# A change to a kernel

A Trainium2 kernel in Tile. Each change is traced through the code before it is run; then its result is given, and at the end why.

## The inputs

From the reference program:

~~~python
D_MODEL = 1024
BATCH = 1
SEQ = 1024
DEPTH = 2
N_MIXERS = 2
N_ATTN_LAYERS = (DEPTH + 1) // 2
N_HGRN_LAYERS = DEPTH // 2
ATTN_HEAD_DIM = 64
ATTN_HEADS = D_MODEL // ATTN_HEAD_DIM
DILATED_PATTERNS = ((128, 1), (512, 4), (2048, 16))
N_GROUPS = len(DILATED_PATTERNS)
ROPE_THETA = 10000.0
HGRN_EXPAND = 128
HGRN_HEADS = D_MODEL // HGRN_EXPAND
HGRN_DK = HGRN_EXPAND
HGRN_DV = D_MODEL // HGRN_HEADS
HGRN_CHUNK = 64
D_FF = 4 * D_MODEL
LN_EPS = 1e-5
RMS_EPS = 1e-6
DEEPNORM_ALPHA = (2 * DEPTH) ** 0.25
DEEPNORM_BETA = (8 * DEPTH) ** -0.25
kernel_name = 'hybrid_dilated_attn_hgrn2_deepnorm'
F32 = jnp.float32
_drawn_inputs = setup_inputs
def setup_inputs(seed: int = 0) -> dict:
    key = jax.random.key(seed)
    ks = jax.random.split(key, 13)
    d_attn_in = N_GROUPS * 3 * ATTN_HEADS * ATTN_HEAD_DIM
    d_attn_out = ATTN_HEADS * ATTN_HEAD_DIM
    d_hgrn_in = 2 * HGRN_HEADS * HGRN_DK + HGRN_HEADS * HGRN_DV
    d_hgrn_out = HGRN_HEADS * HGRN_DV
    nrm = lambda k, shape, scale: jax.random.normal(k, shape, F32) * scale
    return {
        'x': nrm(ks[0], (BATCH, SEQ, D_MODEL), 1.0),
        'attn_w_in': nrm(ks[1], (N_ATTN_LAYERS, D_MODEL, d_attn_in), D_MODEL ** -0.5),
        'attn_w_out': nrm(ks[2], (N_ATTN_LAYERS, d_attn_out, D_MODEL), d_attn_out ** -0.5 * DEEPNORM_BETA),
        'hgrn_w_in': nrm(ks[3], (N_HGRN_LAYERS, D_MODEL, d_hgrn_in), D_MODEL ** -0.5),
        'hgrn_w_out': nrm(ks[4], (N_HGRN_LAYERS, d_hgrn_out, D_MODEL), d_hgrn_out ** -0.5 * DEEPNORM_BETA),
        'hgrn_norm_g': 1.0 + nrm(ks[5], (N_HGRN_LAYERS, d_hgrn_out), 0.02),
        'lb_logits': nrm(ks[6], (DEPTH, HGRN_HEADS * HGRN_DK), 0.1),
        'ln_mix_g': 1.0 + nrm(ks[7], (DEPTH, D_MODEL), 0.02),
        'ln_mix_b': nrm(ks[8], (DEPTH, D_MODEL), 0.02),
        'ln_ffn_g': 1.0 + nrm(ks[9], (DEPTH, D_MODEL), 0.02),
        'ln_ffn_b': nrm(ks[10], (DEPTH, D_MODEL), 0.02),
        'ffn_w_up': nrm(ks[11], (DEPTH, D_MODEL, D_FF), D_MODEL ** -0.5),
        'ffn_w_down': nrm(ks[12], (DEPTH, D_FF, D_MODEL), D_FF ** -0.5 * DEEPNORM_BETA),
    }
def setup_inputs(seed=0):
    import zlib
    import numpy as np
    out = dict(_drawn_inputs(seed))
    spreads = {}
    factors = {'hgrn_norm_g': 60.239, 'lb_logits': 8.0}
    for name, (base, spread) in spreads.items():
        noise = np.random.default_rng([zlib.crc32(name.encode()), seed]).standard_normal(out[name].shape)
        drawn = base * np.exp(spread * noise) if base else spread * noise
        out[name] = __import__('jax').numpy.asarray(drawn.astype(out[name].dtype))
    for name, factor in factors.items():
        out[name] = (out[name] * factor).astype(out[name].dtype)
    return out
~~~

## The kernel

This version passes the check below. Parts that the changes do not touch are left out, as marked.

~~~python
import math
from contextlib import ExitStack
import concourse.bass as bass
import concourse.tile as tile
from concourse import mybir
from concourse.masks import make_identity
from concourse._compat import with_exitstack
F32 = mybir.dt.float32
F32R = mybir.dt.float32r
U8 = mybir.dt.uint8
AF = mybir.ActivationFunctionType
ALU = mybir.AluOpType
AX = mybir.AxisListType
P = 128
D = 1024
S = 1024
NK = D // P
HD = 64
NPAIR = 8
DIL = (1, 4, 8)
GORD = (2, 1, 0)
NG = 3
FF = 4096
NFF = FF // P
ALPHA = 4 ** 0.25
LN_EPS = 1e-5
RMS_EPS = 1e-6
CH = 64
NCH = S // CH
NSLOT = 49
NPRE = 2
PREA = 3
SPILL = (6, 5)
NKA = (6, 7)
EARLY = (2, 0)
NAHEAD = 8
NSTAY = 4
LATE = (2, 2, 2, 1)
LOADUP = 6
SPLITUP = 3
SPLITAH = 5
HOLD = 5
LOADDN = 8
SPLITDN = 2
SPLIT3 = 4
SHIFT = 4
AHEADDN = 4
LOADW = 8
SPLITW = 5
KEEP = (9, 11, 13, 15, 17, 19, 23)
NMIX = 7
VISITS = {(2, 1): ((3, 8), (10, 13), (15, 18)), (0, 2): ((3, 6), (8, 11), (13, 18)),
          (1, 0): ((3, 6), (8, 11), (12, 15), (17, 20))}
VISITS_END = {(2, 1): ((3, 7), (10, 13), (14, 17)), (0, 2): ((5, 8), (9, 12), (13, 18)),
              (1, 0): ((6, 9), (10, 12), (13, 15), (16, 18))}
ROPE = {(2, 1): (((-5, -3, -2, -1), (4, 7, 7, 8)), ((-2, 0, 1, 2), (5, 8, 9, 9))),
        (0, 2): (((-5, -3, -2, -1), (4, 7, 8, 8)), ((-2, 0, 1, 2), (5, 10, 11, 11))),
        (1, 0): (((-5, -3, -2, -1), (4, 8, 8, 8)), ((-2, 0, 1, 2), (5, 10, 11, 11)))}
ROPE_END = {(0, 2): (((-3, -1, 0, 0), (3, 4, 5, 5)), ((-1, 1, 2, 3), (4, 7, 8, 9))),
            (1, 0): (((-4, -2, -2, -1), (3, 5, 6, 6)), ((-1, 3, 4, 4), (4, 7, 8, 9)))}
MIXING = (3, 4, 7, 8, 9, 11, 12)
MIXING_LATE = (4, 5, 11, 12, 13, 14, 15)
MIXING_HELD = (7, 8, 11, 12, 13, 14, 15)
MIXING_END = (3, 4, 5, 6, 7, 8, 9)
MIXED = (14, 17)
# ... lines 66 to 90 left out
):
    nc = tc.nc
    cp = ctx.enter_context(tc.tile_pool(name="cp", bufs=1))
    up = ctx.enter_context(tc.tile_pool(name="up", bufs=NSLOT))
    wp = ctx.enter_context(tc.tile_pool(name="wp", bufs=4))
    sp = ctx.enter_context(tc.tile_pool(name="sp", bufs=4))
    ps = ctx.enter_context(tc.tile_pool(name="ps", bufs=1, space=bass.MemoryType.PSUM))
    dp = ctx.enter_context(tc.tile_pool(name="dp", bufs=1, space=bass.MemoryType.DRAM))
    def U(name, dt=F32):
        return up.tile([P, 1024], dt, name=name, tag="u")
    def bank(tag, name):
        return ps.tile([P, 512], F32, name=name, tag=tag, bufs={"mm": 3, "s": 2, "pt": 2, "o": 1}[tag])
    def small(shape, name, bufs=4, dt=F32):
        return sp.tile(shape, dt, name=name, tag=name, bufs=bufs)
    act = nc.scalar.activation
    class in_order:
        def __init__(self, engines, loose=()):
            self.engines, self.loose = engines, loose
        def __enter__(self):
            self.first = len(nc.cur_bb.bb.instructions)
        def __exit__(self, *_):
            before = {}
            for i in list(nc.cur_bb.bb.instructions)[self.first:]:
                if i.engine in self.engines and i.name not in self.loose:
                    if i.engine in before:
                        tc.add_manual_dep(i, before[i.engine], mybir.DependencyInfo(
                            mybir.DependencyClass.NoSync, mybir.DependencyReason.DATA), reason="in_order")
                    before[i.engine] = i.name
    nc.scalar.preload_act_table_set("natural_log_exp_and_others")
    ident = cp.tile([P, P], F32, name="ident")
    make_identity(nc, ident)
    eps_ln = cp.tile([P, 1], F32, name="eps_ln")
    nc.gpsimd.memset(eps_ln, LN_EPS)
    eps_rms = cp.tile([P, 1], F32, name="eps_rms")
    nc.gpsimd.memset(eps_rms, RMS_EPS)
    one = cp.tile([P, 1], F32, name="one")
    nc.gpsimd.memset(one, 1.0)
    def split(raw, hi, lo):
        act(hi, raw, AF.Copy)
        nc.vector.tensor_sub(lo, raw, hi.bitcast(F32))
    def w_load(ap, name):
        raw = U(name + "r")
        nc.sync.dma_start(raw, ap)
        hi = U(name + "h", F32R)
        lo = U(name + "l", F32R)
        split(raw, hi, lo)
        return hi, lo
    class XT:
        def __init__(self, name):
            self.hi = [U(name + "h", F32R) for _ in range(NK // 2)]
            self.lo = [U(name + "l", F32R) for _ in range(NK // 2)]
        def h(self, k, c=slice(0, 512)):
            return self.hi[k // 2][:, (k % 2) * 512 + c.start:(k % 2) * 512 + c.stop]
        def l(self, k, c=slice(0, 512)):
            return self.lo[k // 2][:, (k % 2) * 512 + c.start:(k % 2) * 512 + c.stop]
    def new_xT(half, name):
        return XT(name)
    def proj(w, xs):
        wh = w[0].rearrange("p (k c) -> p k c", c=P)
        wl = w[1].rearrange("p (k c) -> p k c", c=P)
        o = bank("mm", "pmm")
        for k in range(NK):
            nc.tensor.matmul(o, wh[:, k], xs.h(k), start=k == 0, stop=False)
            nc.tensor.matmul(o, wh[:, k], xs.l(k), start=False, stop=False)
            nc.tensor.matmul(o, wl[:, k], xs.h(k), start=False, stop=k == NK - 1)
        return o
    def rows(ps_t, a, w, t, dm, ks, start, stop):
        n = len(ks)
        for i, k in enumerate(ks):
            ah, al = a[k]
            wh, wl = w[k][:2]
            c = slice(dm * 512, dm * 512 + 512)
            nc.tensor.matmul(ps_t, ah(t), wh[:, c], start=start and i == 0, stop=False)
            nc.tensor.matmul(ps_t, ah(t), wl[:, c], start=False, stop=False)
            nc.tensor.matmul(ps_t, al(t), wh[:, c], start=False, stop=stop and i == n - 1)
    def bcast_rows(ap, name):
        t = U(name)
        nc.sync.dma_start(t, ap.rearrange("(o d) -> o d", o=1).broadcast_to([P, D]))
        return t
    def ln_math(z, gB, bB, store=None):
        st = small([P, 2, 6], "lnst")
# ... lines 172 to 192 left out
    def z_tr(z):
        out_ = []
        for j in range(2):
            pt = bank("pt", "lnpt")
            for i in range(4):
                k = j * 4 + i
                nc.tensor.transpose(pt[:, i * P:(i + 1) * P], z[:, k * P:(k + 1) * P], ident)
            out_.append(pt)
        return out_
    def put(his, los, src, c, eng=None):
        src = src.rearrange("p (k c) -> p k c", c=P)
        for i in range(2):
            hi = his[i].rearrange("p (k c) -> p k c", c=512)[:, :, c]
            lo = los[i].rearrange("p (k c) -> p k c", c=512)[:, :, c]
            act(hi, src[:, 2 * i:2 * i + 2], AF.Copy)
            (eng or nc.vector).tensor_sub(lo, src[:, 2 * i:2 * i + 2], hi.bitcast(F32))
    def ln_tr(t, z, xs):
        x_ = xs[t // 4]
        c = slice((t % 4) * P, (t % 4) * P + P)
        for j, pt in enumerate(z_tr(z)):
            put(x_.hi[2 * j:2 * j + 2], x_.lo[2 * j:2 * j + 2], pt, c)
    class Fast:
        def __init__(self, name):
            self.name, self.parts, self.raw, self.seen = name, {}, {}, []
        def tiles(self, n):
            if n not in self.parts:
                self.parts[n] = ([U(f"{self.name}{n}h", F32R) for _ in range(2)],
                                 [U(f"{self.name}{n}l", F32R) for _ in range(2)])
            return self.parts[n]
        def h(self, n, k):
            return self.parts[n][0][k // 2][:, (k % 2) * 512:(k % 2) * 512 + 512]
        def l(self, n, k):
            return self.parts[n][1][k // 2][:, (k % 2) * 512:(k % 2) * 512 + 512]
        def keep(self, n, t):
            if (n, t % 4 // 2) not in self.raw:
                self.raw[n, t % 4 // 2] = U(f"{self.name}{n}r")
            return self.raw[n, t % 4 // 2][:, (t % 2) * 512:(t % 2) * 512 + 512]
        def add(self, t, z):
# ... lines 231 to 235 left out
            def scratch(n):
                return wp.tile([P, 512], F32, name=f"fs{n}", tag="p" if n % 2 else "pts")
            def put_(n, src, eng=None):
                put(*self.tiles(n), src, c, eng)
            if half == 0:
# ... lines 241 to 268 left out
            put_("T4", t4)
    def parts_of(src, name):
        t = U(name, F32R)
        split(src, t[:, 0:512], t[:, 512:1024])
        return t
    def attention(pre):
# ... lines 275 to 280 left out
        def block(u, t):
            pr, g = units[u]
            return (g * 3 + t) * NPAIR + pr
        pairs = [[(block(u, 1), block(u, 0)) if kind == "qk" else (block(u + 1, 2), block(u, 2))
                  for kind, u in items] for items in groups]
        ORDERS = ((2, 1, 6, 7, 4, 5, 3), (3, 5, 1, 6, 7, 4, 2))
        seq = [(gi, i, j) for gi in range(len(groups)) for i in ORDERS[gi % 2] for j in range(len(groups[gi]))]
        begin_of = [min(n for n, q in enumerate(seq) if q[0] == gi) for gi in range(len(groups))] + [len(seq)]
        L, R = slice(0, 512), slice(512, 1024)
        xtd = dp.tile([7, 2, P, 2048], F32, name="xtd")
        opT, xr, xc = {}, {}, {}
        def load_x(b):
            half, k0 = int(b[1]) - 1, (int(b[0]) - 1) * 2048
            xr[b] = [U("x" + b) for _ in range(2)]
            for q in range(2):
                nc.sync.dma_start(xr[b][q], xT[half, :, k0 + q * 1024:k0 + (q + 1) * 1024])
        def combine_x(name, x, y, eng):
            xc[name] = [U("x" + name) for _ in range(2)]
            for q in range(2):
                eng.tensor_sub(xc[name][q], x[q], y[q])
        def make_T(i):
# ... lines 302 to 313 left out
            for q in range(2):
# ... lines 315 to 317 left out
                else:
                    split(src[q], hi[q], lo[q])
            return hi, lo
        def keep_T(m):
            for n, part in enumerate(opT[m]):
                for q in range(2):
                    nc.sync.dma_start(xtd[ORDERS[0][m] - 1, n][:, q * 1024:(q + 1) * 1024], part[q].bitcast(F32))
        def get_T(m, n):
# ... lines 326 to 328 left out
            if m < 7:
                if m not in opT:
                    opT[m] = make_T(i)
                return
            if m % 7 == 0 or m == 8:
                opT[m] = opT[m - 1 if m % 7 == 0 else 5]
                return
# ... lines 336 to 341 left out
        def load_w(n):
            if n >= len(seq):
                return
            gi, i, j = seq[n]
            for half in {1: (0,), 2: (0,), 6: (0, 1), 7: (0, 1), 3: (0, 1), 5: (1,), 4: (1,)}[i]:
                if (gi, j, half) not in raw:
                    raw[gi, j, half] = U("w" + "ab"[half])
                    nc.sync.dma_start(raw[gi, j, half], w_attn[pairs[gi][j][half]])
        comb = {}
        def split_w_(n):
# ... lines 352 to 354 left out
            v = nc.vector
            a = [raw[gi, j, half][:, c] if (gi, j, half) in raw else None for half in (0, 1) for c in (L, R)]
            back = gi % 2
            if i == 3 and back:
# ... lines 359 to 372 left out
        def sums(gi, j, a):
            v = nc.vector
            if (gi, j) not in comb:
                t = U("wc")
                comb[gi, j] = t[:, L], t[:, R]
                v.tensor_add(t[:, L], a[2], a[3])
                if gi % 2:
                    return
            s1, s2 = comb[gi, j]
            v.tensor_sub(s2, s1, a[0])
        def back_first(n):
            return n < len(seq) and seq[n][1] == 3 and seq[n][0] % 2
        def sums_ahead(n):
            for k in (n, n + 2):
                if back_first(k):
                    gi, _, j = seq[k]
                    sums(gi, j, [raw[gi, j, half][:, c] for half in (0, 1) for c in (L, R)])
        def high_w(n):
            if n not in srcs:
                return
            src = srcs.pop(n)
            t = H[n] = U("H", F32R)
            act(t[:, L], src, AF.Copy)
            loose.add(nc.cur_bb.bb.instructions[-1].name)
            lows[n] = src
        srcs, lows, loose = {}, {}, set()
        def low_w(n):
            if n in lows:
                v = nc.vector
                v.tensor_sub(H[n][:, R], lows.pop(n), H[n][:, L].bitcast(F32))
        mask = cp.tile([P, 384], F32, name="mask")
        sel = cp.tile([P, NG * P], F32R, name="bsel")
        frow = U("frow", F32R)
        mdram = dp.tile([NPAIR, NG, 2, 2, S], F32, name="mdram")
        def constants():
            nc.sync.dma_start(cosT, cos_t)
            nc.sync.dma_start(sinT, sin_t)
            nc.sync.dma_start(mask, masks)
            selw = wp.tile([P, 512], F32, name="selw", tag="p")[:, :NG * P]
            nc.sync.dma_start(selw, bsel)
            act(sel, selw, AF.Copy)
            nc.gpsimd.memset(frow.bitcast(F32), 0.0)
        def nat(ap, g):
            d = DIL[g]
            return ap if d == 1 else ap.rearrange("p (n r) -> p n r", r=d)
        def cls(tl, g):
            d = DIL[g]
            return tl if d == 1 else tl.rearrange("p (r n) -> p n r", r=d)
        class Inner:
            def __init__(self, u, hold):
                self.pr, self.g = units[u]
                self.u, self.hold = u, hold
                self.chunks = [tuple(range(8))] if self.g == 2 else [(0, 1, 2, 3), (4, 5, 6, 7)]
                self.at_, self.p, self.pt, self.s = {}, {}, {}, {}
                self.sS = small([P, 2, 2, 8], "stats", 4)
            def prev(self, b):
                return (self.g == 0 and b > 0) or (self.g == 1 and b % 2 == 1)
            def halves(self, c):
                bl = self.chunks[c]
                return bl[:len(bl) // 2], bl[len(bl) // 2:]
            def banks(self, c):
                bl = self.chunks[c]
                if self.g == 2:
                    return [bl[k:k + 2] for k in range(0, 8, 2)]
                if self.g == 1:
                    return [(bl[0], bl[2]), (bl[1],), (bl[3],)]
                return [(b,) for b in bl]
            def qk(self, c):
                qT, kT = res[self.u, 0], res[self.u, 1]
                for half, bl in enumerate(self.halves(c)):
                    sb = [bank("pt" if half else "s", "s") for _ in range(2)]
                    o = 0
                    for b in bl:
                        n = 256 if self.prev(b) else 128
                        k0 = (b - 1 if self.prev(b) else b) * P
                        for h in range(2):
                            nc.tensor.matmul(sb[h][:, o:o + n], qT[h * HD:(h + 1) * HD, b * P:(b + 1) * P],
                                             kT[h * HD:(h + 1) * HD, k0:k0 + n], start=True, stop=True,
                                             skip_group_check=True)
                        self.s[b] = [t[:, o:o + n] for t in sb]
                        o += n
                for bl in self.banks(c):
                    t = wp.tile([P, 512], F32, name="p", tag="p")
                    for k, b in enumerate(bl):
                        w = 512 if self.prev(b) else 256
                        self.p[b] = t[:, k * 256:k * 256 + w].rearrange("p (h n) -> p h n", h=2)
                    self.at_[bl] = t
            def soft(self, c, step):
                for b in self.chunks[c][2 * step:2 * step + 2]:
                    prev = self.prev(b)
                    m = mask[:, 0:256] if prev else (mask[:, 256:384] if self.g == 2 else mask[:, 128:256])
                    p, sb = self.p.pop(b), self.s.pop(b)
                    for h in range(2):
                        nc.vector.tensor_tensor_reduce(p[:, h], sb[h], m, -0.125, 3.0e38, op0=ALU.add, op1=ALU.min,
                                                       accum_out=self.sS[:, 0, h, b:b + 1])
                    for h in range(2):
                        act(p[:, h], p[:, h], AF.Exp, bias=self.sS[:, 0, h, b:b + 1], scale=-1.0,
                            accum_out=self.sS[:, 1, h, b:b + 1])
            def ptr(self, c, other=False):
                kept = None
                for k, bl in enumerate(self.banks(c)):
                    p = self.at_.pop(bl)
                    w = 512 if len(bl) == 2 or self.prev(bl[0]) else 256
                    pt = bank("pt" if k in ((1, 2) if other else (2, 3)) else "s", "ppt")
                    for o in range(0, w, P):
                        nc.tensor.transpose(pt[:, o:o + P], p[:, o:o + P], ident)
                    if self.hold:
                        if k % 2 == 0:
                            kept = U("ptk")
                        t = kept[:, k % 2 * 512:k % 2 * 512 + 512]
                    else:
                        t = wp.tile([P, 512], F32, name="pts", tag="pts")
                    act(t[:, :w], pt[:, :w], AF.Copy)
                    for i, b in enumerate(bl):
                        self.pt[b] = t[:, i * 256:]
            def vtrans(self, j, where="o"):
                if j == 0:
                    self.vn = U("vn")
                vT = ep[self.u, "v"]
                pt = bank(where, "vpt")
                for i in range(4):
                    b = j * 4 + i
                    nc.tensor.transpose(pt[:, i * P:(i + 1) * P], vT[:, b * P:(b + 1) * P], ident)
                act(self.vn[:, j * 512:(j + 1) * 512], pt, AF.Copy)
                if j:
                    del ep[self.u, "v"]
            def pv(self, c):
                g, d = self.g, DIL[self.g]
                if ogs[self.pr][g] is None:
                    ogs[self.pr][g] = U("og")
                og = ogs[self.pr][g]
                for b in (4, 5, 6, 7, 0, 1, 2, 3) if g == 2 else self.chunks[c]:
                    if b % 4 == 0:
                        o = bank("pt" if g == 2 and b else "o", "o")
                    t = self.pt.pop(b)
                    nb = 2 if self.prev(b) else 1
                    for i in range(nb):
                        kb = b - nb + 1 + i
                        for h in range(2):
                            nc.tensor.matmul(o[h * HD:(h + 1) * HD, (b % 4) * P:(b % 4 + 1) * P],
                                             self.vn[:, kb * P + h * HD:kb * P + (h + 1) * HD],
                                             t[:, (h * nb + i) * P:(h * nb + i + 1) * P],
                                             start=i == 0, stop=i == nb - 1, skip_group_check=True)
                    if b % 4 == 3:
                        hb = b // 4
                        if d == 1:
                            act(og[:, hb * 512:(hb + 1) * 512], o, AF.Copy)
                        else:
                            r = d // 2
                            act(og.rearrange("p (n r) -> p r n", r=d)[:, hb * r:(hb + 1) * r, :],
                                o.rearrange("p (r n) -> p r n", r=r), AF.Copy)
            def stats(self):
                pt = bank("o", "mpt")
                nc.tensor.transpose(pt[:32, 0:P], self.sS.rearrange("p w a b -> p (w a b)"), ident)
                self.sr = small([32, P], "sr", 2)
                act(self.sr, pt[:32, 0:P], AF.Copy)
            def stats_out(self):
                nc.gpsimd.dma_start(mdram[self.pr, self.g].rearrange("w h (b q) -> (w h b) q", q=P), self.sr)
        def stats_in(pr, g):
            ml_, md, d = ml[pr], mdram[pr, g], DIL[g]
            if d == 1:
                nc.gpsimd.dma_start(ml_[:, :, 0, :], md.rearrange("w h (i n) -> (h i) w n", n=P))
                return
            for w in range(2):
                for h in range(2):
                    nc.gpsimd.dma_start(
                        ml_[8 * h:8 * h + 8, w, g, :].rearrange("i (r n) -> i r n", r=d),
                        md[w, h].rearrange("(r i n) -> i r n", r=d, i=8))
        def combine(pr, ml, frow):
            def cv(tl, g):
                d = DIL[g]
                return tl if d == 1 else tl.rearrange("p (r n) -> p n r", r=d)
            m = ml[:, 0]
            l = ml[:, 1]
            v = nc.vector
            mn = small([16, P], "mn", 1)
            v.tensor_tensor(nat(mn, 1), nat(m[:, 0], 1), cv(m[:, 1], 1), op=ALU.min)
            v.tensor_tensor(nat(mn, 2), nat(mn, 2), cv(m[:, 2], 2), op=ALU.min)
            for g in range(NG):
                v.tensor_sub(cv(m[:, g], g), nat(mn, g), cv(m[:, g], g))
            yield
            act(m, m, AF.Exp)
            yield
            v.tensor_mul(l, l, m)
# ... lines 557 to 565 left out
            yield
            act(fh, l, AF.Copy)
            yield
            v.tensor_sub(fl, l, fh.bitcast(F32))
            for i, f in enumerate((fh, fl)):
                yield
                for g in range(NG):
                    r = 4 * g + 2 * i
                    nc.gpsimd.dma_start(frow[r:r + 2, :].bitcast(F32).rearrange("h (i t) -> h i t", t=P),
                                      f[:, g, :].bitcast(F32))
        def combine_mul(pr, og, hb, frow):
            c = slice(hb * 512, hb * 512 + 512)
            acc = og[0]
            for g in GORD:
                fb = bank("s", "fb")
                nc.tensor.matmul(fb, sel[:, g * P:(g + 1) * P], frow[:, c], start=True, stop=True)
                nc.vector.tensor_mul(og[g][:, c], og[g][:, c], fb)
                if g != GORD[-1]:
                    yield
            nc.vector.tensor_add(og[2][:, c], og[2][:, c], og[1][:, c])
            nc.vector.tensor_add(acc[:, c], acc[:, c], og[2][:, c])
            yield
            if hb:
                if pr < SPILL[0]:
                    nc.gpsimd.dma_start(ond[0, pr], acc)
                    oN.append(ond[0, pr])
                else:
# ... lines 593 to 596 left out
        def at(slot, f, first=False):
            fill.setdefault(slot, []).insert(0 if first else len(fill.get(slot, [])), f)
        ep, acc, part = {}, {}, {}
        ml, ogs = {}, {}
        def half_of(tile, h, d):
            if d == 1:
                return tile[:, h * 512:h * 512 + 512]
            n = 512 // d
            return tile.rearrange("p (r n) -> p n r", r=d)[:, h * n:(h + 1) * n, :]
        def product(n):
# ... lines 607 to 609 left out
            if begin:
                acc[j] = bank("mm", "pmm")
            o, w = acc[j], H.pop(n)
            hi, lo = opT[m_of(n)]
            for k in range(4):
                wh, wl = w[:, k * P:(k + 1) * P], w[:, 512 + k * P:512 + (k + 1) * P]
                c = slice(k % 2 * 512, k % 2 * 512 + 512)
                nc.tensor.matmul(o, wh, hi[k // 2][:, c], start=begin and k == 0, stop=False, skip_group_check=True)
                nc.tensor.matmul(o, wh, lo[k // 2][:, c], start=False, stop=False, skip_group_check=True)
                nc.tensor.matmul(o, wl, hi[k // 2][:, c], start=False, stop=end and k == 3, skip_group_check=True)
            v = nc.vector
            kind, u = groups[gi][j]
# ... lines 622 to 677 left out
        def m_of(n):
            return seq[n][0] * 7 + ORDERS[seq[n][0] % 2].index(seq[n][1])
        rots = {}
        def rope(u, t, step):
            e, v = ep[u, "qk"[t]], nc.vector
            if step == 0:
# ... lines 684 to 700 left out
        def visit_a(u, c):
            while pend:
                pend.pop(0)()
            inner[u].qk(c)
        def visit_b(u, c, halves):
            w = inner[u]
            for k, (q, h) in enumerate(halves):
                unit(q).vtrans(h, "s" if k else "o")
            w.ptr(c, len(halves) > 1)
            if c == len(w.chunks) - 1:
                w.stats()
            if not w.hold:
                pend.append(lambda: w.pv(c))
        def unit(u):
            pr = units[u][0]
            if pr not in ml:
                ml[pr] = small([16, 2, NG, P], "ml", 1)
                ogs[pr] = [None] * NG
            if u not in inner:
                inner[u] = Inner(u, u >= len(units) - 4)
            return inner[u]
        def begin_mix(pr):
            if pr == NPAIR - 1:
                frows[pr] = U("frow", F32R)
                nc.gpsimd.memset(frows[pr].bitcast(F32), 0.0)
            steps = combine(pr, ml[pr], frows.get(pr, frow))
            muls[pr] = [lambda: next(steps, None)] * NMIX
            for hb in range(2):
                m_ = combine_mul(pr, ogs[pr], hb, frows.get(pr, frow))
                muls[pr] += [lambda m_=m_: next(m_, None)] * 3
                tails[pr, hb] = lambda m_=m_: next(m_, None)
# ... lines 732 to 846 left out
        def __init__(self, w_dram, name, mixer):
            self.w_dram, self.name, self.mixer = w_dram, name, mixer
            self.w, self.raw, self.xo = {}, {}, [None, None]
        def load_w(self, k):
            raw = U("wor")
            self.w[k] = (U("woh", F32R), U("wol", F32R), raw)
            self.split_w(k, 0)
# ... lines 854 to 859 left out
            def steps():
                for k in range(PREA):
                    raw = self.w[k][2]
                    hi, lo = U("woh", F32R), U("wol", F32R)
                    self.w[k] = hi, lo, raw
                    split(raw[:, :512], hi[:, :512], lo[:, :512])
                    yield
                    self.split_k(k, 0)
                    yield
            return steps()
        def split_w(self, k, dm):
            hi, lo, raw = self.w[k]
            c = slice(dm * 512, dm * 512 + 512)
            nc.sync.dma_start(raw[:, c], self.w_dram[k][:, c])
            split(raw[:, c], hi[:, c], lo[:, c])
            if dm == 1:
                self.w[k] = (hi, lo)
        def load(self, k, oN, h):
            if k >= SPILL[self.mixer]:
                self.raw[k] = oN[k]
                return
            self.raw[k] = U("onr")
            c = slice(h * 512, h * 512 + 512)
            nc.sync.dma_start(self.raw[k][:, c], oN[k][:, c])
        def split_k(self, k, h):
            if self.xo[h] is None:
                self.xo[h] = new_xT(h, self.name + "o")
            split(self.raw[k][:, h * 512:(h + 1) * 512], self.xo[h].h(k), self.xo[h].l(k))
        def pre(self, oN):
            for k in range(NPRE):
                self.load(k, oN, 0)
                self.load_w(k)
            for k in range(NPRE):
                self.split_k(k, 0)
# ... lines 894 to 910 left out
        def load_z(t):
            while len(z) <= min(t, 7):
                zt = U("z")
                nc.sync.dma_start(zt, resid(len(z)))
                z.append(zt)
# ... lines 916 to 920 left out
        def tick():
            count[0] += 1
            while fill and count[1] * ticks < count[0] * total:
                for f in fill.pop(0):
                    f()
                count[1] += 1
        def stage_a(tiles, ks):
            os = [bank("mm", "pmm") for _ in tiles]
            for k in ks:
                for (t, dm), o in zip(tiles, os):
                    rows(o, a, w, t, dm, (k,), k == ks[0], k == ks[-1])
                    tick()
            for (t, dm), o in zip(tiles, os):
                c = slice(dm * 512, dm * 512 + 512)
                nc.vector.scalar_tensor_tensor(z[t][:, c], z[t][:, c], ALPHA, o, op0=ALU.mult, op1=ALU.add)
                parts[t, dm] = ks
        ahead = [k for k in range(NK)]
        def second(n):
            for _ in range(n):
                if ahead and len(oN) > ahead[0]:
                    k = ahead.pop(0)
                    pr.load(k, oN, 1)
                    split_k(k, 1)
# ... lines 944 to 973 left out
        def tr(t):
            xn.add(t, z[t])
# ... lines 976 to 1008 left out
    def ffn(li, xf, late, res, gB_ap, bB_ap, last, pre=None):
        hd = hds[li]
        SRC = ("A11", "A12", "S4", "A22", "S1", "S2", "S3")
        NB = ("11", "21", "22", "T4", "T1", "T2", "T3")
        NP = NFF // 2
        v = nc.vector
        L, R = slice(0, 512), slice(512, 1024)
# ... lines 1016 to 1019 left out
        st = [{} for _ in range(NP)]
        def key(p, half, i):
            return p, half, p < NAHEAD and i < 3
        def load_up(n):
# ... lines 1024 to 1035 left out
        def split_up(n):
# ... lines 1037 to 1046 left out
            if i in (6, 7):
                c1 = wp.tile([P, 512], F32, name="wc1", tag="p")
                c2 = wp.tile([P, 512], F32, name="wc2", tag="pts")
# ... lines 1050 to 1057 left out
            high_up(p, i, a22 if i == 4 else comb[p][i])
        def high_up(p, i, src):
            t = H[p, i] = U("H", F32R)
            act(t[:, L], src, AF.Copy)
            lows.append((t, src))
        lows = []
        def low_up():
            while lows:
                t, src = lows.pop(0)
                v.tensor_sub(t[:, R], src, t[:, L].bitcast(F32))
        def pair_tile(p, name):
            if name not in st[p]:
                st[p][name] = U("up" + name)
            return st[p][name][:, L], st[p][name][:, R]
        def acc(p, i):
            n = "A" if i < 3 else "B" if i in (6, 7) else "D" if i == 4 else "C"
            if n not in st[p]:
                even = ("mm", "mm", "mm")
                odd = ("s", "s", "o")
                tags = odd if p % 2 else even
                st[p][n] = bank("mm" if p < NAHEAD and n == "A" else tags["ABCD".index(n) % 3], "pup")
            return st[p][n]
        def store(p, n, ap):
            nc.sync.dma_start(hd[SRC.index(n), p], ap)
        def square(p, n, c):
            act(c, c, AF.Relu)
            act(c, c, AF.Square)
            if n:
                store(p, n, c)
# ... lines 1087 to 1129 left out
        sums = []
        def sum_up(n):
            for f, o_, a_, b_, p, name in [sums.pop(0) for _ in range(min(n, len(sums)))]:
                f(o_, a_, b_)
                store(p, name, o_)
        ORD = (1, 6, 7, 5, 4, 2)
        PASS = ((0, 1), (2,), (3,))
# ... lines 1137 to 1139 left out
        def held(n, j):
            if (n, j // 2) not in hold:
                hold[n, j // 2] = U("hold")
            return hold[n, j // 2][:, (j % 2) * 512:(j % 2) * 512 + 512]
# ... lines 1144 to 1175 left out
        def split_down(n):
            if n >= len(steps):
                return
            if n in ops:
                return
            first = len(nc.cur_bb.bb.instructions)
            split_step(n)
            if n - HOLD in begun:
                for i in list(nc.cur_bb.bb.instructions)[first:]:
                    tc.add_manual_dep(i, begun[n - HOLD], mybir.DependencyInfo(
                        mybir.DependencyClass.NoSync, mybir.DependencyReason.DATA), reason="hold")
        def split_step(n):
            i, j, qs = steps[n]
            t, r = rows_.pop(n)
            if i == 3:
                S_ = wp.tile([P, 512], F32R, name="d3s", tag="pts")
# ... lines 1192 to 1199 left out
            S_ = parts_of(t, "dS")
# ... lines 1201 to 1233 left out
        z, sb, norm, todo = {}, {}, {}, []
        def piece(n, q):
            if (n, q // 2) not in sb:
                sb[n, q // 2] = U("sb" + n)
            return sb[n, q // 2][:, (q % 2) * 512:(q % 2) * 512 + 512]
        def residual(q0):
            for t in range(q0, q0 + 4):
                z[t] = U("z")
                nc.sync.dma_start(z[t], res[t * P:(t + 1) * P, :])
        def mix(t, c, other):
            v.scalar_tensor_tensor(z[t][:, c], z[t][:, c], ALPHA, other, op0=ALU.mult, op1=ALU.add)
        def plus(t, c, o):
            v.tensor_add(z[t][:, c], o, z[t][:, c])
        xn = [None, None]
        def tr(t):
            if xn[t // 4] is None:
                xn[t // 4] = new_xT(t // 4, f"f{li}n")
            ln_tr(t, z[t], xn)
        def norm_of(t):
            if last:
                ln_math(z[t], norm["g"], norm["b"], out[t * P:(t + 1) * P, :])
                return
            ln_math(z[t], norm["g"], norm["b"])
            nc.sync.dma_start(x3d[t * P:(t + 1) * P, :], z[t])
        def finish(t):
            norm_of(t)
            if not last:
                tr(t)
# ... lines 1262 to 1365 left out
    def hgrn_consts():
        lg = cp.tile([P, 2, 8], F32, name="lg")
        nc.sync.dma_start(lg, lb_logits)
        cc = {}
        def c8(name):
            cc[name] = cp.tile([P, 8], F32, name="hc_" + name)
            return cc[name]
# ... lines 1373 to 1375 left out
        e = cp.tile([P, 2, 8], F32, name="hc_e")
# ... lines 1377 to 1388 left out
        v.tensor_scalar(oml, lb, -1.0, 1.0, op0=ALU.mult, op1=ALU.add)
        def safe_ln(src, name):
            t = c8(name)
            v.tensor_scalar(t, src, 1e-18, None, op0=ALU.max)
            act(t, t, AF.Ln)
            return t
        def cut(t, src, name):
            m = c8(name)
            v.tensor_scalar(m, src, 0.0, None, op0=ALU.is_gt)
            v.tensor_mul(t, t, m)
            v.tensor_scalar(m, m, -1.0, 1e30, op0=ALU.add, op1=ALU.mult)
            v.tensor_add(t, t, m)
        A = safe_ln(lb, "A")
        cut(A, lb, "Am")
        C = safe_ln(oml, "C")
# ... lines 1404 to 1414 left out
        CA = c8("CA")
        v.tensor_sub(CA, C, A)
        g = cp.tile([P, 8], F32, name="hg")
        nc.sync.dma_start(g, hgrn_g)
        cm = cp.tile([P, 512], U8, name="cm")
        cmf = wp.tile([P, 512], F32, name="cmf", tag="p")
# ... lines 1421 to 1424 left out
        def __init__(self):
            self.order = [(hd, t) for hd in range(8) for t in (1, 0, 2)]
            self.loaded = {}
        def prefetch(self, i):
            if i < len(self.order) and i not in self.loaded:
                hd, t = self.order[i]
                self.loaded[i] = w_load(w_hgrn[t * 8 + hd], "w")
    def hgrn(xs, late, consts, pre, gw):
# ... lines 1433 to 1439 left out
        def head_pieces(hd, kd, kd2, qd, vT, dec, oNt):
            st = {}
            def trans(src, name):
                d = U(name)
                for j in range(2):
                    pt = bank("pt", "hpt")
                    for i in range(4):
                        b = j * 4 + i
                        nc.tensor.transpose(pt[:, i * P:(i + 1) * P], src[:, b * P:(b + 1) * P], ident)
                    act(d[:, j * 512:(j + 1) * 512], pt, AF.Copy)
                st[name] = d
            def amat(j):
                s = bank("s", "as")
                for i in range(4):
                    t = j * 4 + i
                    nc.tensor.matmul(s[:, i * P:(i + 1) * P], kd[:, t * P:(t + 1) * P], qd[:, t * P:(t + 1) * P],
                                     start=True, stop=True, skip_group_check=True)
                nc.vector.copy_predicated(aTs[j], cm, s)
# ... lines 1458 to 1475 left out
            def state(c):
                return st["S"][c // 8][:, (c % 8) * P:(c % 8 + 1) * P]
            def omats():
                os = [bank("o", "ho"), bank("s", "ho")]
                for t in range(8):
                    cs = slice(t % 4 * P, (t % 4 + 1) * P)
                    nc.tensor.matmul(os[t // 4][:, cs], aTs[t // 4][:, cs], st["vn"][:, t * P:(t + 1) * P],
                                     start=t % 4 == 0, stop=False, skip_group_check=True)
                for c in range(1, NCH):
                    cs = slice(c // 2 % 4 * P, (c // 2 % 4 + 1) * P)
                    nc.tensor.matmul(os[c // 8][(c % 2) * CH:(c % 2) * CH + CH, cs], qd[:, c * CH:(c + 1) * CH],
                                     state(c), start=False, stop=c % 8 > 5, skip_group_check=True)
                for j in range(2):
                    onorm(j, os[j])
            def onorm(j, o):
                sq = wp.tile([P, 512], F32, name="sq", tag="p")
# ... lines 1492 to 1501 left out
                on = wp.tile([P, 512], F32, name="on", tag="pts")
# ... lines 1503 to 1505 left out
            def otr(j):
                on = st.pop(("on", j))
                pt = bank("pt", "opt")
                for i in range(4):
                    nc.tensor.transpose(pt[:, i * P:(i + 1) * P], on[:, i * P:(i + 1) * P], ident)
                act(oNt[:, j * 512:(j + 1) * 512], pt, AF.Identity, scale=gT[:, hd:hd + 1])
                if hd < SPILL[1] and j == 1:
                    nc.sync.dma_start(ond[1, hd], oNt)
# ... lines 1514 to 1525 left out
        for hd in range(8):
# ... lines 1527 to 1534 left out
            for t, h in slots:
# ... lines 1536 to 1542 left out
                o = proj(loaded[bi], xs[h])
                act(e[t][:, h * 512:(h + 1) * 512], o, AF.Copy)
                both = (t, 1 - h) in seen
                seen.add((t, h))
                if pend:
                    for f in pend.pop(0):
                        f()
                if late:
                    late.pop(0)()
                if both and t == 1:
                    z = e[1]
                    a1 = U("a1")
                    act(a1, z, AF.Abs)
                    act(a1, a1, AF.Exp, scale=-1.0)
                    act(a1, a1, AF.Ln, bias=one)
                    ls = U("ls")
                    nc.vector.scalar_tensor_tensor(ls, z, 0.0, a1, op0=ALU.min, op1=ALU.subtract)
                    nc.vector.scalar_tensor_tensor(z, z, 0.0, a1, op0=ALU.max, op1=ALU.add)
                    act(a1, ls, AF.Abs, bias=CA[:, hd:hd + 1])
                    act(a1, a1, AF.Exp, scale=-1.0)
                    act(a1, a1, AF.Ln, bias=one)
                    nc.vector.tensor_scalar(ls, ls, C[:, hd:hd + 1], A[:, hd:hd + 1], op0=ALU.add, op1=ALU.max)
                    nc.vector.tensor_add(ls, ls, a1)
                    nc.vector.tensor_tensor_scan(a1, sm, ls, 0.0, op0=ALU.mult, op1=ALU.add)
                    b = a1
                    bl = b.rearrange("p (c i) -> p c i", i=CH)[:, :, CH - 1:CH]
                    nc.vector.tensor_add(z, z, b)
                    act(ls, z, AF.Exp, bias=C[:, hd:hd + 1], scale=-1.0)
                    zv = z.rearrange("p (c i) -> p c i", i=CH)
                    nc.vector.tensor_tensor(zv, bl.broadcast_to([P, NCH, CH]), zv, op=ALU.subtract)
                    act(z, z, AF.Exp, bias=C[:, hd:hd + 1])
                    dec = small([P, NCH], "dec", 2)
                    act(dec, bl.rearrange("p c i -> p (c i)"), AF.Exp)
                    cur.update(kd=ls, kd2=z, dec=dec, b=b)
                if both and t == 0:
                    q = e[0]
                    a3 = U("a3")
                    act(a3, q, AF.Abs)
                    act(a3, a3, AF.Exp, scale=-1.0)
                    act(a3, a3, AF.Ln, bias=one)
                    nc.vector.scalar_tensor_tensor(a3, q, 0.0, a3, op0=ALU.min, op1=ALU.subtract)
                    nc.vector.tensor_add(a3, a3, cur["b"])
                    act(a3, a3, AF.Exp)
                    nc.vector.tensor_mul(q, q, a3)
                    cur["qd"] = q
# ... lines 1588 to 1594 left out
    ond = dp.tile([2, NK, P, S], F32, name="ond")
    hds = [dp.tile([7, NFF // 2, P, 512], F32, name=f"hd{i}") for i in range(2)]
    p1d = dp.tile([2, NAHEAD, P, 512], F32, name="p1d")
    x1d = dp.tile([S, D], F32, name="x1d")
    x3d = dp.tile([S, D], F32, name="x3d")
    x5d = dp.tile([S, D], F32, name="x5d")
# ... lines 1601 to 1609 left out
    xf, late = outproj_ln(pr, oN, fill, lambda t: x3d[t * P:(t + 1) * P, :],
                          ln_mix_g[1], ln_mix_b[1], x5d)
    ffn(1, xf, late, x5d, ln_ffn_g[1], ln_ffn_b[1], True)
def _constants():
    import numpy as np
    f = np.float32
    half = HD // 2
    inv = (f(10000.0) ** (-np.arange(half, dtype=f) * f(2.0 / HD))).astype(f)
    ang = inv[:, None] * np.arange(S, dtype=f)[None, :]
    c, s = np.cos(ang).astype(f), np.sin(ang).astype(f)
    cos_t = np.concatenate([c, c, c, c], 0)
    sin_t = np.concatenate([-s, s, -s, s], 0)
    qi = np.arange(P)[:, None]
    kj = np.arange(P)[None, :]
    neg = f(-1.0e30)
    prev = np.where(kj >= qi, f(0), neg)
    own = np.where(kj <= qi, f(0), neg)
    pk = np.where((kj <= qi) & (kj % 2 == qi % 2), f(0), neg)
    masks = np.concatenate([prev, own, pk], 1).astype(f)
    cm = ((kj >= qi) & (kj // CH == qi // CH)).astype(f)
    cmask = np.tile(cm, (1, 4))
    sm = np.ones((P, S), f)
    sm[:, ::CH] = 0.0
    rows = np.arange(P)[:, None]
    bsel = np.concatenate([((rows // 4 == g) & (rows % 2 == np.arange(P)[None, :] // HD)).astype(f)
                           for g in range(NG)], 1)
    return {"cos_t": cos_t, "sin_t": sin_t, "masks": masks, "cmask": cmask, "smask": sm, "bsel": bsel}
def _arrays(inputs):
    import numpy as np
    i = {k: np.asarray(v) for k, v in inputs.items()}
    def cols(w):
        n = w.shape[-1] // P
        return w.reshape(NK, P, n, P).transpose(2, 1, 0, 3).reshape(n, P, NK * P)
    x = i["x"][0]
    xt = x.T.reshape(NK, P, 2, 512).transpose(2, 1, 0, 3).reshape(2, P, NK * 512)
    arr = {
# ... lines 1646 to 1656 left out
        "ln_ffn_b": i["ln_ffn_b"],
        "w_up": np.stack([cols(i["ffn_w_up"][l]) for l in range(2)]),
        "w_down": i["ffn_w_down"].reshape(2, NFF, P, D),
    }
    arr.update(_constants())
    return {k: np.ascontiguousarray(v) for k, v in arr.items()}
def kernel(**inputs):
    import numpy as np
    import concourse.bacc as _bacc
    import concourse.tile as _tile
# ... lines 1667 to 1670 left out
    args = [nc.dram_tensor(k, v.shape, _mybir.dt.from_np(v.dtype), kind="ExternalInput").ap()
            for k, v in arrays.items()]
    o = nc.dram_tensor("out_0_dram", (S, D), F32, kind="ExternalOutput").ap()
# ... lines 1674 to 1678 left out
~~~

## The check

Each version is built for the chip and then run in the instruction-level simulator with its race detector on. The run must end, and the outputs must be finite and agree with the reference within bounds. A version can fail by a data race, a semaphore race, a deadlock, NaN or inf, wrong values, a read of memory that it has not written, or a refusal by the build. The simulator fills memory that was never written with NaN and refuses most reads of bytes that still belong to an earlier tile. Tile gives a tile its slot at its first write; tiles of one tag take their slots in the order in which the code first writes them, while other ready work may be reordered; a deadlock over slots is found when the kernel is built. The race detector takes semaphore waits and drains, with what follows from them, as order. Queue order serves between TensorE's matmuls and transposes, except in the row-tile case below; on another engine it does not order a compute instruction's write after an earlier compute instruction's read, whatever the distance. It also counts as data races, when nothing orders them, two engines on one PSUM bank and 32-partition quadrant, reads included; two matmuls from different row tiles of one tiling mode into one bank and quadrant; and two Pool instructions in which different Q7 cores both read or both write the same 16 partitions, the cores being counted from each operand's start partition. A wait on an engine's compute instruction covers its earlier compute instructions. Most reads of SBUF or PSUM bytes last written under another tensor's name are refused, padding included.

## Change 1, to the kernel above

~~~diff
--- before.py
+++ after.py
@@ -17,7 +17,7 @@
 NK = D // P
 HD = 64
 NPAIR = 8
-DIL = (1, 4, 8)
+DIL = (1, 4, 16)
 GORD = (2, 1, 0)
 NG = 3
 FF = 4096
@@ -26,6 +26,7 @@
 LN_EPS = 1e-5
 RMS_EPS = 1e-6
 CH = 64
+CL = 64
 NCH = S // CH
 NSLOT = 49
 NPRE = 2
@@ -400,7 +401,7 @@
             if n in lows:
                 v = nc.vector
                 v.tensor_sub(H[n][:, R], lows.pop(n), H[n][:, L].bitcast(F32))
-        mask = cp.tile([P, 384], F32, name="mask")
+        mask = cp.tile([P, 320], F32, name="mask")
         sel = cp.tile([P, NG * P], F32R, name="bsel")
         frow = U("frow", F32R)
         mdram = dp.tile([NPAIR, NG, 2, 2, S], F32, name="mdram")
@@ -433,12 +434,25 @@
             def banks(self, c):
                 bl = self.chunks[c]
                 if self.g == 2:
-                    return [bl[k:k + 2] for k in range(0, 8, 2)]
+                    return [bl[:4], bl[4:]]
                 if self.g == 1:
                     return [(bl[0], bl[2]), (bl[1],), (bl[3],)]
                 return [(b,) for b in bl]
             def qk(self, c):
                 qT, kT = res[self.u, 0], res[self.u, 1]
+                if self.g == 2:
+                    for half, bl in enumerate(self.halves(c)):
+                        sb = bank("pt" if half else "s", "s")
+                        t = wp.tile([P, 512], F32, name="p", tag="p")
+                        for k in range(8):
+                            o, cl = slice(k * CL, k * CL + CL), slice((half * 8 + k) * CL, (half * 8 + k + 1) * CL)
+                            for h in range(2):
+                                r = slice(h * HD, (h + 1) * HD)
+                                nc.tensor.matmul(sb[r, o], qT[r, cl], kT[r, cl], start=True, stop=True,
+                                                 skip_group_check=True)
+                            self.s[half * 8 + k], self.p[half * 8 + k] = sb[:, o], t[:, o]
+                        self.at_[bl] = t
+                    return
                 for half, bl in enumerate(self.halves(c)):
                     sb = [bank("pt" if half else "s", "s") for _ in range(2)]
                     o = 0
@@ -458,9 +472,19 @@
                         self.p[b] = t[:, k * 256:k * 256 + w].rearrange("p (h n) -> p h n", h=2)
                     self.at_[bl] = t
             def soft(self, c, step):
+                if self.g == 2:
+                    st = self.sS.rearrange("p w a b -> p w (a b)")
+                    cs = range(4 * step, 4 * step + 4)
+                    for k in cs:
+                        nc.vector.tensor_tensor_reduce(self.p[k], self.s.pop(k), mask[:, 256:256 + CL], -0.125, 3.0e38,
+                                                       op0=ALU.add, op1=ALU.min, accum_out=st[:, 0, k:k + 1])
+                    for k in cs:
+                        p = self.p.pop(k)
+                        act(p, p, AF.Exp, bias=st[:, 0, k:k + 1], scale=-1.0, accum_out=st[:, 1, k:k + 1])
+                    return
                 for b in self.chunks[c][2 * step:2 * step + 2]:
                     prev = self.prev(b)
-                    m = mask[:, 0:256] if prev else (mask[:, 256:384] if self.g == 2 else mask[:, 128:256])
+                    m = mask[:, 0:256] if prev else mask[:, 128:256]
                     p, sb = self.p.pop(b), self.s.pop(b)
                     for h in range(2):
                         nc.vector.tensor_tensor_reduce(p[:, h], sb[h], m, -0.125, 3.0e38, op0=ALU.add, op1=ALU.min,
@@ -472,8 +496,8 @@
                 kept = None
                 for k, bl in enumerate(self.banks(c)):
                     p = self.at_.pop(bl)
-                    w = 512 if len(bl) == 2 or self.prev(bl[0]) else 256
-                    pt = bank("pt" if k in ((1, 2) if other else (2, 3)) else "s", "ppt")
+                    w = 512 if len(bl) > 1 or self.prev(bl[0]) else 256
+                    pt = bank("pt" if k in ((1, 2) if other else (1,) if self.g == 2 else (2, 3)) else "s", "ppt")
                     for o in range(0, w, P):
                         nc.tensor.transpose(pt[:, o:o + P], p[:, o:o + P], ident)
                     if self.hold:
@@ -484,7 +508,7 @@
                         t = wp.tile([P, 512], F32, name="pts", tag="pts")
                     act(t[:, :w], pt[:, :w], AF.Copy)
                     for i, b in enumerate(bl):
-                        self.pt[b] = t[:, i * 256:]
+                        self.pt[b] = t[:, i * (P if self.g == 2 else 256):]
             def vtrans(self, j, where="o"):
                 if j == 0:
                     self.vn = U("vn")
@@ -501,9 +525,24 @@
                 if ogs[self.pr][g] is None:
                     ogs[self.pr][g] = U("og")
                 og = ogs[self.pr][g]
-                for b in (4, 5, 6, 7, 0, 1, 2, 3) if g == 2 else self.chunks[c]:
+                if g == 2:
+                    o = [bank(tag, "o") for tag in ("o", "pt")]
+                    for b in range(8):
+                        t = self.pt.pop(b)
+                        for h in range(2):
+                            for k in range(2):
+                                r = slice(k * CL, (k + 1) * CL)
+                                nc.tensor.matmul(o[k][h * HD:(h + 1) * HD, b * CL:(b + 1) * CL],
+                                                 self.vn[r, b * P + h * HD:b * P + (h + 1) * HD],
+                                                 t[r, h * CL:(h + 1) * CL], start=True, stop=True,
+                                                 skip_group_check=True)
+                    for k in range(2):
+                        act(og.rearrange("p (n r k) -> p k r n", r=8, k=2)[:, k],
+                            o[k].rearrange("p (r n) -> p r n", r=8), AF.Copy)
+                    return
+                for b in self.chunks[c]:
                     if b % 4 == 0:
-                        o = bank("pt" if g == 2 and b else "o", "o")
+                        o = bank("o", "o")
                     t = self.pt.pop(b)
                     nb = 2 if self.prev(b) else 1
                     for i in range(nb):
@@ -535,6 +574,11 @@
                 return
             for w in range(2):
                 for h in range(2):
+                    if g == 2:
+                        src = md.rearrange("w h s -> (w h s)").rearrange("(w c h q) -> w c h q", w=2, h=2, q=CL)
+                        nc.gpsimd.dma_start(ml_[8 * h:8 * h + 8, w, g, :].rearrange("i (r n) -> i r n", r=d),
+                                            src[w, :, h].rearrange("c (i n) -> i c n", i=8))
+                        continue
                     nc.gpsimd.dma_start(
                         ml_[8 * h:8 * h + 8, w, g, :].rearrange("i (r n) -> i r n", r=d),
                         md[w, h].rearrange("(r i n) -> i r n", r=d, i=8))
@@ -1624,7 +1668,7 @@
     neg = f(-1.0e30)
     prev = np.where(kj >= qi, f(0), neg)
     own = np.where(kj <= qi, f(0), neg)
-    pk = np.where((kj <= qi) & (kj % 2 == qi % 2), f(0), neg)
+    pk = np.where(kj[:, :CL] <= qi % CL, f(0), neg)
     masks = np.concatenate([prev, own, pk], 1).astype(f)
     cm = ((kj >= qi) & (kj // CH == qi // CH)).astype(f)
     cmask = np.tile(cm, (1, 4))
~~~

### Trace

1. The hunks, in order.
- `DIL[2]` 8→16: strides in `nat`, `cls`, `cv`, `half_of`, `stats_in`.
- `CL = 64`: new constant.
- `mask` [P,384]→[P,320].
- `banks`, g=2: two groups of four blocks.
- `qk`, g=2: one PSUM bank per half ("s", then "pt"), 16 matmuls into each; one "p" tile per half.
- `soft`, g=2: 16 classes, `sS` viewed as [P,2,16]; the mask choice of the old path loses its g=2 arm.
- `ptr`: width test `len(bl) > 1`, bank tag for k=1, `self.pt[b]` step 128.
- `pv`, g=2: banks "o" and "pt", 32 matmuls, two ScalarE copies into `og`; the old loop always takes "o".
- `stats_in`, g=2: new DRAM view of `mdram`.
- `pk`: [128,64] mask.

2. Do the mask shapes agree? `kj[:, :CL]` is [1,64] and `qi % CL` is [128,1], so `pk` is [128,64]. The concatenation has 128+128+64 = 320 columns, equal to the tile. `mask[:, 256:320]` is `pk`, causal in the query index modulo 64. The reference pattern (2048,16) gives 16 classes of 1024/16 = 64 positions, and its window covers a whole class. The mask fits that.

3. The `qk` matmuls, by hand. The line is `matmul(sb[r, o], qT[r, cl], kT[r, cl], start=True, stop=True)` with `r = slice(h*64, (h+1)*64)`.
- half 0, k=0, h=0: operands at partitions 0–63, columns 0–63; output partitions 0–63, columns 0–63.
- half 0, k=0, h=1: operands at partitions 64–127; output partitions 64–127, columns 0–63.
- half 0, k=3: o = 192:256, cl = 192:256.
- half 1, k=7: o = 448:512, cl = 960:1024, the last columns in bounds.
K = 64, M = 64, N = 64. Each output is 64 fp32 columns inside a 512-column bank.

4. Do two row tiles meet in one bank and quadrant in `qk`? The Trainium skill, "TensorE: Matmul & The Clock Gate", says the row of the tile position follows the operands' start partition and the column follows the output's. So h=0 is tile (0,0), writing quadrants 0–1, and h=1 is tile (64,64), writing quadrants 2–3. The old code gave each head a bank; the new code shares one. The check counts row tiles into one bank and quadrant. Here each quadrant of `sb` receives matmuls from one row tile only, because `r` indexes both the output and the operands. The Trainium skill, "PSUM — Partial Sum Buffer", quotes a vendor warning worded per bank, while its measured collisions are per bank and quadrant. The check's wording closes this, with some doubt left.

5. Do the written-bits matter? Every new matmul has `start=True, stop=True`. Later starts clear bits and leave data, and nothing accumulates. All 128×512 elements of `sb` are written by the 16 matmuls.

6. `soft`. Steps 0–3 give `cs` = 0..3, 4..7, 8..11, 12..15; the old path took blocks `2*step:2*step+2` of eight, also four steps. The caller is left out. `self.s[k]` is [128,64] in PSUM, the mask is in SBUF, so VectorE has one PSUM tensor input. Output `t[:, o]` is SBUF. `st[:, 0, k]` and `st[:, 1, k]` cover all 32 columns of `sS`, so `stats` reads no unwritten byte. The eight classes of a half write all 512 columns of the "p" tile before `ptr`. VectorE reads the bank and ScalarE touches only SBUF, and Tile places the waits between the reduce and the `Exp`.

7. Keys. `halves(0)` yields (0,1,2,3) and (4,5,6,7); `banks(0)` yields the same tuples, so `self.at_.pop(bl)` finds both. For g=1, `len(bl) > 1` picks the same group as `== 2`.

8. `ptr`. w = 512, four transposes per bank. Block j of half `half` has rows (h, q) and columns (class 2j or 2j+1 of the half, key). After the transpose, partitions are (k, key) and columns (h, q). `self.pt[b] = t[:, i*128:]` with b = 4·half + i holds classes 2b and 2b+1. For i=3 the view is 128 wide, and `pv` reads at most columns 64:128. With `hold`, k=0 allocates `kept` and k=1 uses its right half.

9. `pv` values. `vn` block b has on its partitions the class-ordered positions 128b..128b+127, that is class 2b on 0–63 and class 2b+1 on 64–127. `vn[r, b*P+h*64 : +64]` and `t[r, h*64 : +64]` share `r`, so keys match. The product is [64 dv, 64 q] at `o[k][h*64.., b*64..]`. For b=0: columns 0:64; b=7: 448:512. Both banks are written in full.

10. Row tiles in `pv`? Row tile k=0 writes only `o[0]` and k=1 only `o[1]`: `o = [bank(tag, "o") for tag in ("o", "pt")]` gives two live tiles, hence two banks. A collision would have arisen with one bank; this line prevents it. Against earlier full-array writers of those slots stands the tile release, which waits on their ScalarE readers.

11. The `og` scatter. In `"p (n r k) -> p k r n"` with r=8, k=2, position = 16n + 2r + k, n < 64. `o[k]` as [r=b, n] holds class 2b+k, query n, whose natural position is 16n + 2b + k. They agree. Class 15, query 63 lands at 1023. The two copies together cover all 1024 columns and read different banks.

12. Statistics. The transpose of `sS` gives row w·16 + c, column h·64 + q. `stats_out` stores row R at flat offset 128R: the view `(w h b) q` has offset 2048w + 1024h + 128b, which is 128 times the row index. So the flat offset is 2048w + 128c + 64h + q, matching `(w c h q)` with c = 16. `src[w, :, h]` is [16,64]; q = 8i′ would be wrong, but `"c (i n) -> i c n", i=8` gives q = 8i + n with n < 8. Destination row 8h+i, column r·8 + n with r = c. Natural position: 16(8i+n) + c = 128i + 16n + c. `cv` views `(r n) -> n r` and `nat` views `(n r)` with r=16, so the element meets column 16n + r of row i. Consistent. Each DMA has 128 runs of 32 bytes, as many bytes as before, and a contiguous last dimension. The flattening of `md` is over a contiguous slice.

13. Slots. `qk` for g=2 falls from two "s" and two "pt" to one each, "p" tiles from four to two, "pts" from four to two. `pv` still takes one "pt" and one "o", now open together. A cycle needs a holder of "pt" or "o" whose release depends on this `pv`. `visit_a` runs the pending `pv` before `qk`; among the earlier holders, `ppt`, `vpt`, `mpt` are each released by a copy written right after its transposes, and the half-1 score bank by the reduces in `soft`, written before `ptr`. In `ptr`, k=0 takes "s" while a "s" slot is free or freed by `soft`; k=1 takes "pt" after `soft` frees it. No cycle appears in these lines.

14. `half_of` with d=16: n = 32, view [P,32,16] = 512 elements. `rope`, the tail of `product` and the scheduling loop are left out.

15. Weighing. Indices, coverage, masks and statistics agree at each place traced, and demand on slots falls. The riskiest new access is the pair of row tiles sharing `sb` in `qk`, closed by `sb[r, o]` keeping each in its own quadrants; second is `pv`, closed by the two-bank line. The forecast is a pass, with a data race on that shared bank as the likeliest alternative.

Verdict before the run: it passes the check (chance of passing: 77 in 100).

### Result

The version passed the check. It also gave the right result on a Trainium2 chip.

## Why change 1 passed

A near version failed with a data race:

~~~text
PsumBankConflict: PSUM bank conflict (core 0): PE WRITE(o_1002) and the earlier PE WRITE(o_1002) both use PSUM bank 5, partitions 0-31, and nothing orders them: the earlier instruction is PE instruction #434 and engine PE is only synchronized with PE instructions through #408. PSUM collision: two Tensor Engine matmuls from different row tiles (stationary operands at SBUF partitions 0 and 64, tiling mode 64x64) write the same PSUM bank quadrant (partitions 0-63 and 0-63) without ordering. The PE array runs different row tiles of one tiling mode concurrently; on trn2 this is NRT error 1004 (PSUM_COLLISION) at 4 or more fp32 columns per matmul and silently wrong sums at 1-2 columns.
[cut]
~~~

From that version to this one:

~~~diff
--- before.py
+++ after.py
@@ -526,19 +526,25 @@
                     ogs[self.pr][g] = U("og")
                 og = ogs[self.pr][g]
-                for b in (4, 5, 6, 7, 0, 1, 2, 3) if g == 2 else self.chunks[c]:
-                    if b % 4 == 0:
-                        o = bank("pt" if g == 2 and b else "o", "o")
-                    t = self.pt.pop(b)
-                    nb = 2 if self.prev(b) else 1
-                    if g == 2:
-                        for k in range(2):
-                            r = slice(k * CL, (k + 1) * CL)
-                            for h in range(2):
-                                q = (b % 4) * P + k * CL
-                                nc.tensor.matmul(o[h * HD:(h + 1) * HD, q:q + CL],
+                if g == 2:
+                    o = [bank(tag, "o") for tag in ("o", "pt")]
+                    for b in range(8):
+                        t = self.pt.pop(b)
+                        for h in range(2):
+                            for k in range(2):
+                                r = slice(k * CL, (k + 1) * CL)
+                                nc.tensor.matmul(o[k][h * HD:(h + 1) * HD, b * CL:(b + 1) * CL],
                                                  self.vn[r, b * P + h * HD:b * P + (h + 1) * HD],
                                                  t[r, h * CL:(h + 1) * CL], start=True, stop=True,
                                                  skip_group_check=True)
-                    for i in range(0 if g == 2 else nb):
+                    for k in range(2):
+                        act(og.rearrange("p (n r k) -> p k r n", r=8, k=2)[:, k],
+                            o[k].rearrange("p (r n) -> p r n", r=8), AF.Copy)
+                    return
+                for b in self.chunks[c]:
+                    if b % 4 == 0:
+                        o = bank("o", "o")
+                    t = self.pt.pop(b)
+                    nb = 2 if self.prev(b) else 1
+                    for i in range(nb):
                         kb = b - nb + 1 + i
                         for h in range(2):
~~~

The g=2 path now runs 64x64 matmuls whose operands start at partition 0 or 64, so two row tiles are in flight together. The rule is stated in the check and repeated in the message: two matmuls from different row tiles of one tiling mode may not write the same bank and quadrant unordered. The Trainium skill, "PSUM — Partial Sum Buffer", reports the same collision on trn2.

`pv` is the exposed place, because the row tile follows `r = slice(k * CL, (k + 1) * CL)` while the output partitions follow `h`. The near version wrote `o[h * HD:(h + 1) * HD, q:q + CL]` for both k into one tile. The message names stationary operands at partitions 0 and 64, both writing partitions 0-63 of `o_1002`, which fits h=0 with k=0 and then k=1. Disjoint columns did not help.

This version has `o = [bank(tag, "o") for tag in ("o", "pt")]` and writes `o[k]`: two live tiles, two banks, one row tile each.

In `qk` both heads share `sb`, but `matmul(sb[r, o], qT[r, cl], kT[r, cl], ...)` uses one `r` for operands and output, so each quadrant has a single row tile. The old loop stays on one bank because its stationary `self.vn` slice spans all 128 partitions.

The trace in hindsight. Step 10 decided it: "A collision would have arisen with one bank" is what the near version's message shows. The doubt in step 4 about the shared `sb` is settled for the check, and the chip run gave right values; step 15 ranked it above `pv`, where the near version failed.

Step 12 has one stray phrase, and its numbers hold. "q = 8i′ would be wrong" objects to nothing: q = 8i + n is right. "128 runs of 32 bytes, as many bytes as before" is true: the bytes are equal, 4096. It leaves unsaid that the old g=2 transfer had 64 runs of 64 bytes, so the runs doubled.

Steps 6, 13 and 14 rested on the left-out scheduling loop, `rope` and `product`; the pass settles them for this build.

To carry over. When a change cuts the contraction to 64 partitions, so that matmul operands start at partition 0 or 64, list for each PSUM bank and quadrant which operand start partitions write it. Two different starts of one tiling mode, with no wait or explicit drain between them, need separate banks or separate quadrants; separate columns are not enough.
